# A change to a kernel

A Trainium2 kernel in Tile. Each change is traced through the code before it is run; then its result is given, and at the end why.

## The inputs

From the reference program:

~~~python
D_MODEL = 1024
BATCH = 1
SEQ = 512
DEPTH = 2
CTX_LEN = 256
GRID_W = 64
SSD_D_INNER = 2 * D_MODEL
SSD_HEADDIM = 64
SSD_HEADS = SSD_D_INNER // SSD_HEADDIM
SSD_GROUPS = 8
SSD_HPG = SSD_HEADS // SSD_GROUPS
SSD_STATE = 128
SSD_CONV = 5
SSD_CHUNK = 128
SSD_GN = SSD_GROUPS * SSD_STATE
XBC_WIDTH = SSD_D_INNER + 2 * SSD_GN
POOL_WIDTH = D_MODEL
POOL_WINDOWS = (2, 4, 8, 16)
POOL_GROUP = POOL_WIDTH // len(POOL_WINDOWS)
FFN_HIDDEN = -(-(8 * D_MODEL) // (3 * 256)) * 256
IN_COLS = SSD_D_INNER + XBC_WIDTH + 2 * SSD_HEADS + POOL_WIDTH + 2 * D_MODEL
IN_SPLITS = (SSD_D_INNER,
             SSD_D_INNER + XBC_WIDTH,
             SSD_D_INNER + XBC_WIDTH + 2 * SSD_HEADS,
             SSD_D_INNER + XBC_WIDTH + 2 * SSD_HEADS + POOL_WIDTH)
EPS = 1e-6
kernel_name = "hybrid_ssd_pool_dit_block"
_drawn_inputs = setup_inputs
def setup_inputs(seed: int = 0) -> dict:
    key = jax.random.key(seed)
    ks = jax.random.split(key, 24)
    f32 = jnp.float32
    def nrm(k, shape, scale):
        return jax.random.normal(k, shape, f32) * scale
    H = SSD_HEADS
    dt0 = jnp.exp(jax.random.uniform(ks[10], (DEPTH, 2, H), f32, minval=math.log(1e-3), maxval=math.log(1e-1)))
    return {
        "x": nrm(ks[0], (BATCH, SEQ, D_MODEL), 1.0),
        "c": nrm(ks[1], (BATCH, D_MODEL), 1.0),
        "ctx": nrm(ks[2], (BATCH, CTX_LEN, D_MODEL), 1.0),
        "c_ctx": nrm(ks[3], (D_MODEL,), 1.0),
        "w_ada": nrm(ks[4], (DEPTH, D_MODEL, 6 * D_MODEL), 0.5 * D_MODEL ** -0.5),
        "b_ada": nrm(ks[5], (DEPTH, 6 * D_MODEL), 0.02),
        "g_mix": 1.0 + nrm(ks[6], (DEPTH, D_MODEL), 0.05),
        "w_in": nrm(ks[7], (DEPTH, D_MODEL, IN_COLS), D_MODEL ** -0.5),
        "conv_w": nrm(ks[8], (DEPTH, SSD_CONV, XBC_WIDTH), SSD_CONV ** -0.5),
        "conv_b": nrm(ks[9], (DEPTH, XBC_WIDTH), 0.02),
        "dt_bias": dt0 + jnp.log(-jnp.expm1(-dt0)),
        "a_log": jnp.log(jax.random.uniform(ks[11], (DEPTH, 2, H), f32, minval=1.0, maxval=16.0)),
        "d_skip": 1.0 + nrm(ks[12], (DEPTH, 2, H), 0.05),
        "ssd_norm_w": 1.0 + nrm(ks[13], (DEPTH, SSD_D_INNER), 0.05),
        "w_ssd_out": nrm(ks[14], (DEPTH, SSD_D_INNER, D_MODEL), SSD_D_INNER ** -0.5),
        "pool_w": nrm(ks[15], (DEPTH, len(POOL_WINDOWS), POOL_GROUP, POOL_GROUP), POOL_GROUP ** -0.5),
        "pool_scale": 1.0 + nrm(ks[16], (DEPTH, POOL_WIDTH), 0.1),
        "w_pool_out": nrm(ks[17], (DEPTH, POOL_WIDTH, D_MODEL), POOL_WIDTH ** -0.5),
        "w_out": nrm(ks[18], (DEPTH, D_MODEL, D_MODEL), D_MODEL ** -0.5),
        "g_ffn": 1.0 + nrm(ks[19], (DEPTH, D_MODEL), 0.05),
        "w_gate_up": nrm(ks[20], (DEPTH, D_MODEL, 2 * FFN_HIDDEN), D_MODEL ** -0.5),
        "w_down": nrm(ks[21], (DEPTH, FFN_HIDDEN, D_MODEL), FFN_HIDDEN ** -0.5),
        "g_final": 1.0 + nrm(ks[22], (D_MODEL,), 0.05),
    }
def setup_inputs(seed=0):
    import zlib
    import numpy as np
    out = dict(_drawn_inputs(seed))
    spreads = {}
    factors = {'ctx': 8.0,
     'c_ctx': 6.357,
     'g_mix': 2.716,
     'conv_b': 8.0,
     'd_skip': 8.0,
     'ssd_norm_w': 4.934,
     'pool_scale': 2.696,
     'g_ffn': 2.734}
    for name, (base, spread) in spreads.items():
        noise = np.random.default_rng([zlib.crc32(name.encode()), seed]).standard_normal(out[name].shape)
        drawn = base * np.exp(spread * noise) if base else spread * noise
        out[name] = __import__('jax').numpy.asarray(drawn.astype(out[name].dtype))
    for name, factor in factors.items():
        out[name] = (out[name] * factor).astype(out[name].dtype)
    return out
~~~

## The kernel

This version passes the check below. Parts that the changes do not touch are left out, as marked.

~~~python
from contextlib import ExitStack
import numpy as np
import concourse.bass as bass
import concourse.tile as tile
from concourse import mybir
from concourse._compat import with_exitstack
F32 = mybir.dt.float32
F32R = mybir.dt.float32r
AF = mybir.ActivationFunctionType
ALU = mybir.AluOpType
PSUM = bass.MemoryType.PSUM
DRAM = bass.MemoryType.DRAM
P = 128
LAT, CTX = 512, 256
W = LAT + CTX
KT = 8
CO = 514
CW = CO + CTX
GROUPS = 8
EPS = 1e-6
HID = 2816
HT = HID // P
FPARTS = ((0, 8), (8, 8), (16, 6))
C_GMIX, C_GFFN, C_CW, C_CB, C_D0, C_D1 = 0, 8, 16, 176, 208, 224
C_SW, C_PS, C_BADA, C_DTB, C_ALOG, C_GFIN = 240, 256, 264, 312, 313, 377
NPK = 385
M_ID, M_LE, M_GE, M_GT, M_LT, M_ONE, M_MEAN, M_GMEAN = (i * P for i in range(8))
# ... lines 28 to 30 left out
SLOT = 2600.0
class _W:
    def __init__(self, k, src, n, lo):
        self.k, self.src, self.n, self.lo, self.t = k, src, n, lo, None
    def get(self):
        if self.t is None:
            self.t = self.k.load_w(self.src, self.n, self.lo)
        return self.t
class _K:
    def __init__(self, ctx, tc):
        self.tc, self.nc = tc, tc.nc
        self.uid = 0
        self.side, self.t = [], 0.0
        self.cst = ctx.enter_context(self.pool("cst", 1))
        self.wp = ctx.enter_context(self.pool("wp", 2))
        self.ps = ctx.enter_context(tc.tile_pool(name="ps", bufs=1, space=PSUM))
        self.dr = ctx.enter_context(tc.tile_pool(name="dr", bufs=1, space=DRAM))
    def pool(self, name, bufs, side="left"):
        return self.tc.tile_pool(name=name, bufs=bufs, side=side, reuse_waits="tile")
    def nm(self, s):
        self.uid += 1
        return f"{s}_{self.uid}"
    def tile(self, pool, tag, bufs, shape, dt=F32):
        return pool.tile(shape, dt, tag=tag, bufs=bufs, name=self.nm(tag))
    def psum(self, tag):
        return self.ps.tile([P, 512], F32, tag=tag, bufs={"pl": 2, "py": 2}.get(tag, 1), name=self.nm(tag))
    def dscr(self, name, shape):
        return self.dr.tile(shape, F32, tag=name, name=name)
    def load_w(self, src, n, lo_eng):
        nc = self.nc
        raw = self.tile(self.wp, "raw", 3, [P, 1024])
        nc.sync.dma_start(raw[:, :n], src)
        hi = self.tile(self.wp, "whi", 2, [P, 1024], F32R)
        lo = self.tile(self.wp, "wlo", 2, [P, 1024], F32R)
        nc.scalar.copy(hi[:, :n], raw[:, :n])
        e = nc.vector if lo_eng == "V" else nc.gpsimd
        e.tensor_tensor(lo[:, :n], raw[:, :n], hi[:, :n].bitcast(F32), op=ALU.subtract)
        return hi, lo
    def W(self, src, n=1024, lo="V"):
        return _W(self, src, n, lo)
    def tick(self):
        self.t = 0.0
        for g in list(self.side):
            if next(g, StopIteration) is StopIteration:
                self.side.remove(g)
    def drain(self):
        while self.side:
            self.tick()
    def mm3(self, o, w, off, act, c0, c1, first, last, m=P):
        T = self.nc.tensor
        hi, lo = w.get()
        wh, wl = hi[:, off:off + m], lo[:, off:off + m]
        ah, al = act
        T.matmul(o, wh, ah[:, c0:c1], start=first, stop=False)
        T.matmul(o, wl, ah[:, c0:c1], start=False, stop=False)
        T.matmul(o, wh, al[:, c0:c1], start=False, stop=last)
        self.t += 3 * (c1 - c0) / 2.37
        if self.t >= SLOT:
            self.tick()
    def run(self, items, nxt=None):
        for i, it in enumerate(items):
            it["w"].get()
            n = items[i + 1]["w"] if i + 1 < len(items) else nxt
            if n is not None:
                n.get()
            acts, m = it["acts"], it.get("m", P)
            offs = it.get("offs") or [k * m for k in range(len(acts))]
            for c0, c1 in it["rg"]:
                if c0 >= LAT:
                    o = self.psum("pc")[:m, :c1 - c0]
                else:
                    o = self.psum("pl")[:m, :c1 - c0]
                for k, a in enumerate(acts):
                    self.mm3(o, it["w"], offs[k], a, c0, c1, k == 0, k == len(acts) - 1, m)
                it["ev"](o, c0, c1)
FULL = ((0, LAT), (LAT, W))
LATR = ((0, LAT),)
CTXR = ((LAT, W),)
HALVES = (((0, 256),), ((256, 512),))
@with_exitstack
def tile_hybrid_ssd_pool_dit(ctx, tc, xin, cond, wada, pk, win, wdt, wso, wpw, wpo, wo, wgu, wdn,
                             masks, rcount, out):
    nc = tc.nc
    V, A, G, T = nc.vector, nc.scalar, nc.gpsimd, nc.tensor
    K = _K(ctx, tc)
    ctx.enter_context(tc.manual_schedule(engines={mybir.EngineType.PE}))
    cst = K.cst
    mk = cst.tile([P, 8 * P], F32, name="mk")
    nc.sync.dma_start(mk[:], masks)
    ident = mk[:, M_ID:M_ID + P]
    epst = cst.tile([P, 1], F32, name="epst")
    V.memset(epst[:], EPS)
    cnd = cst.tile([P, KT, 2], F32, name="cnd")
    nc.sync.dma_start(cnd[:], cond)
    scnd = cst.tile([P, KT, 32], F32, name="scnd")
# ... lines 126 to 128 left out
    for l in range(2):
        t = cst.tile([P, NPK], F32, name=f"pk{l}")
        nc.sync.dma_start(t[:], pk[l])
        pks.append(t)
        mods.append(cst.tile([P, 6, KT, 2], F32, name=f"mod{l}"))
        d = cst.tile([P, 16], F32, name=f"dsk{l}")
        G.tensor_tensor(d[:], t[:, C_D0:C_D0 + 16], t[:, C_D1:C_D1 + 16], op=ALU.add)
        dsk.append(d)
        a = cst.tile([P, 64], F32, name=f"aneg{l}")
# ... lines 138 to 141 left out
    def adaln_section(l, s, pool, bufs):
        acc = K.psum("py")[:, :256]
        for k in range(KT):
            for hf in range(2):
                w = K.tile(pool, "wada", bufs, [P, 512])
                c0 = s * 1024 + hf * 512
                nc.sync.dma_start(w[:], wada[l, k * P:(k + 1) * P, c0:c0 + 512])
                for q in range(2):
                    j = 2 * hf + q
                    T.matmul(acc[32 * j:32 * j + 32, :], scnd[:, k, :], w[:, q * 256:(q + 1) * 256],
                             start=k == 0, stop=k == KT - 1, tile_position=(0, 32 * j), skip_group_check=True)
                yield
        row = K.tile(pool, "adarow", 1, [P, 256])
        V.tensor_copy(row[:], acc)
        yield
        tp = K.psum("py")
        for h in range(2):
            T.transpose(tp[:, h * P:(h + 1) * P], row[:, h * P:(h + 1) * P], ident)
        m = mods[l][:, s]
        b = pks[l][:, C_BADA + s * KT:C_BADA + (s + 1) * KT]
        for h in range(2):
            V.tensor_tensor(m[:, h::2, :],
                            tp[:, h * P:(h + 1) * P].rearrange("p (j c) -> p j c", c=32)[:, :, 0:2],
                            b[:, h::2].unsqueeze(2).to_broadcast([P, 4, 2]), op=ALU.add)
        if s in scaled:
            g = pks[l][:, scaled[s]:scaled[s] + KT].unsqueeze(2).to_broadcast([P, KT, 2])
            V.scalar_tensor_tensor(m, m, 1.0, g, op0=ALU.add, op1=ALU.mult)
        yield
    def adaln(secs, pool, bufs):
        for l, s in secs:
            yield from adaln_section(l, s, pool, bufs)
    class Rms:
        def __init__(self, pool, c0, c1):
            self.pool, self.c0, self.c1, self.acc = pool, c0, c1, None
        def add(self, t):
            c0, c1 = self.c0, self.c1
            q = K.tile(self.pool, "tmp", 4, [P, W])
            A.activation(q[:, c0:c1], t[:, c0:c1], AF.Square)
            if self.acc is None:
                self.acc = q
            else:
                G.tensor_tensor(self.acc[:, c0:c1], self.acc[:, c0:c1], q[:, c0:c1], op=ALU.add)
        def fin(self, mask):
            c0, c1 = self.c0, self.c1
            r = K.tile(self.pool, "tmp", 4, [P, W])
            for a in range(c0, c1, 512):
                b = min(c1, a + 512)
                o = K.psum("pcb")[:, :b - a]
                T.matmul(o, mk[:, mask:mask + P], self.acc[:, a:b], start=True, stop=True)
                A.activation(r[:, a:b], o, AF.Ln, bias=epst[:])
            A.activation(r[:, c0:c1], r[:, c0:c1], AF.Exp, scale=-0.5)
            return r
    def norm_apply(rms, xt, acts, l, s, j):
        c0, c1 = rms.c0, rms.c1
        r = rms.fin(M_MEAN)
        for k in range(KT):
            t = K.tile(rms.pool, "tmp", 4, [P, W])
            hi, lo = acts[k]
            sh = mods[l][:, s, k, j:j + 1]
            V.scalar_tensor_tensor(t[:, c0:c1], xt[k][:, c0:c1], mods[l][:, s + 1, k, j:j + 1], r[:, c0:c1],
                                   op0=ALU.mult, op1=ALU.mult)
            A.activation(hi[:, c0:c1], t[:, c0:c1], AF.Identity, bias=sh)
            V.scalar_tensor_tensor(lo[:, c0:c1], t[:, c0:c1], sh, hi[:, c0:c1].bitcast(F32),
                                   op0=ALU.add, op1=ALU.subtract)
    def norm_gen(rms, *a):
        yield
        norm_apply(rms, *a)
    def pairs(pool, n=KT):
        return [(K.tile(pool, "h", 16, [P, W], F32R), K.tile(pool, "h", 16, [P, W], F32R)) for _ in range(n)]
    def split(t, hi, lo, n):
        A.copy(hi[:, :n], t[:, :n])
        V.tensor_tensor(lo[:, :n], t[:, :n], hi[:, :n].bitcast(F32), op=ALU.subtract)
    def pool_path(l, acts, cx, dp, first, nxt):
        n = W if cx else LAT
        rg = FULL if cx else LATR
        mdram, D = [], {}
        with K.pool(f"pp{l}", 2) as pp:
            if cx:
                K.side.append(adaln([(0, 2), (0, 4), (0, 3), (0, 5)], pp, 3))
            us = []
            for i in range(2):
                u = pp.tile([P, 912], F32, tag="pu", name=K.nm("pu"))
# ... lines 224 to 230 left out
            def u_item(i):
                gi = i // 2
                u, ul = us[i % 2]
                def ev(o, c0, c1):
                    if c0 == 0:
                        A.copy(ul[:, :, 8:72], o.rearrange("p (r w) -> p r w", w=64))
                    else:
                        A.copy(u[:, 648:904], o)
                    if c1 == n:
                        fin()
                def fin():
                    if gi not in rcs:
                        rcs[gi] = K.tile(pp, "rc", 2, [P, W])
                        nc.sync.dma_start(rcs[gi][:, :n], rcount[gi:gi + 1, :n].to_broadcast([P, n]))
                    rc = rcs[gi]
                    s = K.tile(pp, "sw", 2, [P, 912])
                    e = 912 if cx else 640
                    V.tensor_tensor(s[:, :e - 1], u[:, :e - 1], u[:, 1:e], op=ALU.add)
                    ln = e - 1
                    for st in range(1, gi + 1):
                        sh = 1 << st
                        ln -= sh
                        G.tensor_tensor(s[:, :ln], s[:, :ln], s[:, sh:sh + ln], op=ALU.add)
                    pm = K.tile(pp, "pm", 2, [P, W])
                    o = 8 - (1 << gi)
                    r3 = lambda t: t[:, :LAT].rearrange("p (r w) -> p r w", w=64)
                    V.tensor_tensor(r3(pm), s[:, :640].rearrange("p (r w) -> p r w", w=80)[:, :, o:o + 64], r3(rc),
                                    op=ALU.mult)
                    V.tensor_tensor(r3(pm), r3(pm), ul[:, :, 8:72], op=ALU.subtract)
                    if cx:
                        V.tensor_tensor(pm[:, LAT:], s[:, 640 + o:640 + o + CTX], rc[:, LAT:], op=ALU.mult)
                        V.tensor_tensor(pm[:, LAT:], pm[:, LAT:], u[:, 648:904], op=ALU.subtract)
                    pms[i] = (K.tile(pp, "pq", 20, [P, W], F32R), K.tile(pp, "pq", 20, [P, W], F32R))
                    split(pm, *pms[i], n)
                return dict(w=first if i == 0 and first else K.W(win[l, 48 + i]), acts=acts, rg=rg, ev=ev)
            pww = {}
            def pw_item(gi, ct):
# ... lines 268 to 272 left out
                def ev(o, c0, c1):
                    if c0 == 0:
                        qs[qi] = (K.tile(pp, "pq", 20, [P, W], F32R), K.tile(pp, "pq", 20, [P, W], F32R),
                                  K.tile(pp, "pm", 2, [P, W]))
                    hi, lo, t = qs[qi]
                    A.activation(t[:, c0:c1], o, AF.Copy, scale=pks[l][:, C_PS + qi:C_PS + qi + 1])
                    if c1 == n:
                        split(t, hi, lo, n)
                return dict(w=pww[r], acts=[pms[2 * gi], pms[2 * gi + 1]], offs=[base, base + P], rg=rg, ev=ev)
            def gp_item(c):
                def ev(o, c0, c1):
                    if c0 == 0:
                        ths[c] = K.tile(pp, "th", 3, [P, W])
                    A.activation(ths[c][:, c0:c1], o, AF.Tanh, scale=0.5)
                return dict(w=K.W(win[l, 64 + c]), acts=acts, rg=rg, ev=ev)
            def po_item(c):
                def ev(o, c0, c1):
                    th = ths[c]
                    V.scalar_tensor_tensor(th[:, c0:c1], th[:, c0:c1], 1.0, o, op0=ALU.add, op1=ALU.mult)
                    if c1 == n:
                        d = K.dscr(f"m{c}", [P, W])
                        nc.sync.dma_start(d[:, :n], th[:, :n])
                        mdram.append(d)
                return dict(w=K.W(wpo[l, c]), acts=[qs[k][:2] for k in range(KT)], rg=rg, ev=ev)
            def dt_item():
                def ev(o, c0, c1):
                    if c0 == 0:
                        D["tp"] = tc.tile_pool(name=f"dtmp{l}", bufs=1, reuse_waits="tile")
                        D["tpp"] = D["tp"].__enter__()
                        D["raw"] = D["tpp"].tile([64, W], F32, name=K.nm("dtraw"))
                    A.activation(D["raw"][:, c0:c1], o, AF.Identity, bias=pks[l][:64, C_DTB:C_DTB + 1])
                return dict(w=K.W(wdt[l], 512), acts=acts, m=64, rg=FULL, ev=ev)
# ... lines 305 to 319 left out
    def dt_gen(l, D, dp):
        tp = D["tpp"]
        raw = D["raw"]
# ... lines 323 to 326 left out
        v = tp.tile([P, 384], F32, name=K.nm("dtv"))
        V.tensor_copy(v[:], t[:, :384])
        e = tp.tile([P, 384], F32, name=K.nm("dte"))
# ... lines 330 to 332 left out
        q = tp.tile([P, 384], F32, name=K.nm("dtq"))
# ... lines 334 to 336 left out
        dt = dp.tile([P, 6, 64], F32, name=K.nm("dt"))
        V.scalar_tensor_tensor(dt[:].rearrange("p a b -> p (a b)"), v[:], 0.0, q[:], op0=ALU.max, op1=ALU.add)
        da = tp.tile([P, 2, 6, 32], F32, name=K.nm("da"))
# ... lines 340 to 343 left out
        for _ in range(5):
# ... lines 345 to 349 left out
        aj = dp.tile([P, 6, 64], F32, name=K.nm("aj"))
# ... lines 351 to 354 left out
        dec = dp.tile([P, 2, 6, 32], F32, name=K.nm("dec"))
# ... lines 356 to 359 left out
        wend = dp.tile([P, 6, 64], F32, name=K.nm("wend"))
# ... lines 361 to 367 left out
        ar = tp.tile([64, W], F32, name=K.nm("ar"))
# ... lines 369 to 374 left out
        V.tensor_copy(ar[:, LAT:], t2[:64, :CTX])
        A.activation(er[:], ar[:], AF.Exp)
        nc.sync.dma_start(arow[:].rearrange("c r t -> r c t"), ar[:].rearrange("r (c t) -> r c t", t=P))
        nc.sync.dma_start(erow[:], er[:])
        D.update(dt=dt, aj=aj, dec=dec, wend=wend, arow=arow, erow=erow)
    def ssd_gen(l, g, cvs, z, D, pool, yndram):
        full = l == 0
        n = W if full else LAT
        x, B, C = (cvs["x0"], cvs["x1"]), cvs["B"], cvs["C"]
        h0 = 4 * g
        off = lambda c: P * c if c < 4 else CO + P * (c - 4)
        tok, cs, wts, dst = {}, {}, {}, {}
        order = (4, 5, 0, 1, 2, 3)
        eorder = order if full else order[2:]
        y = []
        bank = {}
        dirs = {3: (1,), 0: (0,)}
        def s1(c):
            o = off(c)
            tr = K.psum("ptr")
            for i, s in enumerate((x[0], x[1], B)):
                T.transpose(tr[:, i * P:(i + 1) * P], s[:, o:o + P], ident)
            tk = K.tile(pool, "tok", 6, [P, 384])
            A.copy(tk[:], tr[:, :384])
            tok[c] = tk
            xw = K.tile(pool, "xw", 2, [P, 2, 4, 64])
            ds = dirs.get(c, (0, 1))
            d0, nd = ds[0], len(ds)
            G.tensor_tensor(xw[:, d0:d0 + nd],
                            tk[:, :256].rearrange("p (h q) -> p h q", h=4).unsqueeze(1).to_broadcast([P, nd, 4, 64]),
                            D["wend"][:, c, :].rearrange("p (d h) -> p d h", d=2)[:, d0:d0 + nd, h0:h0 + 4]
                            .unsqueeze(3).to_broadcast([P, nd, 4, 64]), op=ALU.mult)
            cs[c] = xw
        def step(d, dst_, src, c):
            t = K.tile(pool, "sct", 2, [P, 256])
            G.tensor_tensor(t[:].rearrange("p (h q) -> p h q", h=4),
                            cs[src][:, d, :].rearrange("p (h q) -> p h q", h=4),
                            D["dec"][:, d, c, h0:h0 + 4].unsqueeze(2).to_broadcast([P, 4, 64]), op=ALU.mult)
            V.tensor_tensor(cs[dst_][:, d, :], cs[dst_][:, d, :], t[:], op=ALU.add)
        def s2(c):
            ds = dirs.get(c, (0, 1))
            c0, c1 = ds[0] * 256, (ds[-1] + 1) * 256
            xw = cs[c]
            st = K.psum("pst")
            T.matmul(st[:, c0:c1], tok[c][:, 256:384], xw[:].rearrange("p d h q -> p (d h q)")[:, c0:c1],
                     start=True, stop=True)
            s_ = K.tile(pool, "cs", 6, [P, 2, 256])
            A.copy(s_[:].rearrange("p d q -> p (d q)")[:, c0:c1], st[:, c0:c1])
            cs[c] = s_
            if c == 5:
                step(0, 5, 4, 5)
                step(1, 4, 5, 4)
            elif c in (0, 1, 2):
                step(0, c, 5 if c == 0 else c - 1, c)
            elif c == 3:
                for b in (3, 2, 1):
                    step(1, b, 4 if b == 3 else b + 1, b)
        def cb(c):
            o = off(c)
            ab = K.tile(pool, "ab", 3, [P, 2, 4, P])
            for d in range(2):
                r0 = d * 32 + h0
                nc.sync.dma_start(ab[:, d], D["arow"][c:c + 1, r0:r0 + 4, :].to_broadcast([P, 4, P]))
            ajv = D["aj"][:, c, :].rearrange("p (d h) -> p d h", d=2)[:, :, h0:h0 + 4]
            G.tensor_tensor(ab[:], ab[:], ajv.unsqueeze(3).to_broadcast([P, 2, 4, P]), op=ALU.subtract)
            abf = ab[:].rearrange("p d h i -> p d (h i)")
            V.tensor_tensor(abf[:, 0], abf[:, 0], abf[:, 1], op=ALU.min)
            A.activation(abf[:, 0], abf[:, 0], AF.Exp)
            tr = K.psum("pcb")
            T.matmul(tr[:, :P], B[:, o:o + P], C[:, o:o + P], start=True, stop=True)
            cm = K.tile(pool, "cbm", 2, [P, 2, P])
            V.tensor_tensor(cm[:], tr[:, :P].unsqueeze(1).to_broadcast([P, 2, P]),
                            mk[:, M_LE:M_LE + 2 * P].rearrange("p (a b) -> p a b", a=2), op=ALU.mult)
            wt = K.tile(pool, "wt", 3, [P, 4, P])
            for h in range(4):
                A.activation(wt[:, h], cm[:, 0], AF.Copy, scale=D["dt"][:, c, h0 + h:h0 + h + 1])
            for h in range(4):
                V.scalar_tensor_tensor(wt[:, h], cm[:, 1], D["dt"][:, c, 32 + h0 + h:33 + h0 + h],
                                       wt[:, h], op0=ALU.mult, op1=ALU.add)
            V.tensor_tensor(wt[:], wt[:], ab[:, 0], op=ALU.mult)
            wts[c] = wt
        def intra(c):
            if c == 4:
                bank["c"] = K.psum("py")
            if c == 0:
                bank[0], bank[1] = K.psum("py"), K.psum("py")
            for pr in range(2):
                o = (bank[pr][:, c * P:(c + 1) * P] if c < 4 else
                     bank["c"][:, pr * 256 + (c - 4) * P:pr * 256 + (c - 3) * P])
                for q in range(2):
                    h = 2 * pr + q
                    T.matmul(o[q * 64:(q + 1) * 64, :], tok[c][:, h * 64:(h + 1) * 64],
                             wts[c][:, h], start=True, stop=True, tile_position=(0, 64 * q), skip_group_check=True)
            if c in (3, 5):
                for pr in range(2):
                    if len(y) < 2:
                        y.append(K.tile(pool, "y", 2, [P, W]))
# ... lines 472 to 479 left out
        def inter(pr, d):
            ea = K.tile(pool, "ea", 2, [P, W])
            for q in range(2):
                r = d * 32 + h0 + 2 * pr + q
                nc.sync.dma_start(ea[q * 64:(q + 1) * 64, :n], D["erow"][r:r + 1, :n].to_broadcast([64, n]))
            yb = K.psum("py")
            for c in range(4):
                T.matmul(yb[:, c * P:(c + 1) * P], cs[sin[d][c]][:, d, pr * P:(pr + 1) * P],
                         C[:, c * P:(c + 1) * P], start=True, stop=True)
            V.tensor_tensor(ea[:, :LAT], ea[:, :LAT], yb[:], op=ALU.mult)
            G.tensor_tensor(y[pr][:, :LAT], y[pr][:, :LAT], ea[:, :LAT], op=ALU.add)
            if full:
                c = 5 if d == 0 else 4
                yb = K.psum("pcb")
                T.matmul(yb[:, :P], cs[sin[d][c]][:, d, pr * P:(pr + 1) * P],
                         C[:, off(c):off(c) + P], start=True, stop=True)
                V.tensor_tensor(ea[:, c * P:(c + 1) * P], ea[:, c * P:(c + 1) * P], yb[:, :P], op=ALU.mult)
                G.tensor_tensor(y[pr][:, c * P:(c + 1) * P], y[pr][:, c * P:(c + 1) * P],
                                ea[:, c * P:(c + 1) * P], op=ALU.add)
        lag = 3
        nE = len(eorder)
        sh = 0 if full else 2
        for t in range(3 + sh + nE + lag):
            if t < 6:
                s1(order[t])
            if 2 <= t < 8:
                s2(order[t - 2])
            i = t - 2 - sh
            if 0 <= i < nE:
                cb(eorder[i])
            i -= lag
            if 0 <= i < nE:
                intra(eorder[i])
            yield
        for pr in range(2):
            for d in range(2):
                inter(pr, d)
                yield
        rms = Rms(pool, 0, n)
        for pr in range(2):
            V.tensor_tensor(y[pr][:, :n], y[pr][:, :n], z[pr][:, :n], op=ALU.mult)
            rms.add(y[pr])
        yield
        yield
        r = rms.fin(M_GMEAN)
        for pr in range(2):
            i = 2 * g + pr
            V.scalar_tensor_tensor(y[pr][:, :n], y[pr][:, :n], pks[l][:, C_SW + i:C_SW + i + 1], r[:, :n],
                                   op0=ALU.mult, op1=ALU.mult)
            hi, lo = K.tile(pool, "yr", 2, [P, W], F32R), K.tile(pool, "yr", 2, [P, W], F32R)
            split(y[pr], hi, lo, n)
            dh, dl = K.dscr(f"ynh{i}", [P, W]), K.dscr(f"ynl{i}", [P, W])
            nc.sync.dma_start(dh[:, :n], hi[:, :n].bitcast(F32))
            nc.sync.dma_start(dl[:, :n], lo[:, :n].bitcast(F32))
            yndram.append((dh, dl))
    def final_gen(rms, xt):
        yield
        r = rms.fin(M_MEAN)
        c0, c1 = rms.c0, rms.c1
        for k in range(KT):
            V.scalar_tensor_tensor(xt[k][:, c0:c1], xt[k][:, c0:c1], pks[1][:, C_GFIN + k:C_GFIN + k + 1],
                                   r[:, c0:c1], op0=ALU.mult, op1=ALU.mult)
            nc.sync.dma_start(out[k * P:(k + 1) * P, c0:c1], xt[k][:, c0:c1])
    xd = [K.dscr(f"xs{k}", [P, W]) for k in range(KT)]
    def x_tiles(pool):
        return [K.tile(pool, "x", 8, [P, W]) for _ in range(KT)]
    hpool = K.pool("h0", 16, "right")
    hp = hpool.__enter__()
    h1 = pairs(hp)
    with K.pool("s0", 2) as sp:
        ada = adaln([(0, 1), (0, 0)], sp, 16)
        for _ in ada:
            pass
        xt = x_tiles(sp)
        rl, rc_ = Rms(sp, 0, LAT), Rms(sp, LAT, W)
        for k in range(KT):
            nc.sync.dma_start(xt[k][:], xin[k * P:(k + 1) * P, :])
        for k in range(KT):
            rl.add(xt[k])
        norm_apply(rl, xt, h1, 0, 0, 0)
        for k in range(KT):
            rc_.add(xt[k])
        norm_apply(rc_, xt, h1, 0, 0, 1)
    first = None
    for l in range(2):
        cx = l == 0
        n = W if cx else LAT
        rg = FULL if cx else LATR
        with K.pool(f"dp{l}", 1) as dp:
            w0 = K.W(win[l, 16 + 16])
            mdram, D = pool_path(l, h1, cx, dp, first, w0)
            gdram, yndram = [], []
            with K.pool(f"sd{l}", 2) as sd:
                ups = []
                for i in range(2):
                    u = sd.tile([P, 774], F32, tag="up", bufs=2, name=K.nm("up"))
                    for c0 in (0, 514, 772):
                        G.memset(u[:, c0:c0 + 2], 0.0)
                    ups.append(u)
                cnt = [0]
                def conv_item(ci, key, out_, w=None, lo="V"):
                    r = FULL if (cx or key != "C") else LATR
                    def ev(o, c0, c1):
                        if c0 == 0:
                            out_["u"] = ups[cnt[0] % 2]
                            cnt[0] += 1
                        u = out_["u"]
                        A.copy(u[:, 2:514] if c0 == 0 else u[:, 516:772], o)
                        if c1 != r[-1][1]:
                            return
                        e = CW if len(r) == 2 else LAT
                        t = K.tile(sd, "cv", 7, [P, CW])
                        cw = lambda i: pks[l][:, C_CW + i * 32 + ci:C_CW + i * 32 + ci + 1]
                        G.tensor_scalar(t[:, :e], u[:, 2:2 + e], cw(2), pks[l][:, C_CB + ci:C_CB + ci + 1],
                                        op0=ALU.mult, op1=ALU.add)
                        for i in (0, 1, 3, 4):
                            V.scalar_tensor_tensor(t[:, :e], u[:, i:i + e], cw(i), t[:, :e],
                                                   op0=ALU.mult, op1=ALU.add)
                        A.activation(t[:, :e], t[:, :e], AF.Silu)
                        out_[key] = t
                    return dict(w=w or K.W(win[l, 16 + ci], lo=lo), acts=h1, rg=r, ev=ev)
                def z_item(ci, zs):
                    def ev(o, c0, c1):
                        if c0 == 0:
                            zs.append(K.tile(sd, "z", 2, [P, W]))
                        A.activation(zs[-1][:, c0:c1], o, AF.Silu)
                    return dict(w=K.W(win[l, ci], lo="G"), acts=h1, rg=rg, ev=ev)
                def gate_item(c):
                    st = {}
                    def ev(o, c0, c1):
                        if c0 == 0:
                            st["t"] = K.tile(sd, "tmp", 4, [P, W])
                        A.activation(st["t"][:, c0:c1], o, AF.Tanh, scale=0.5)
                        if c1 == n:
                            d = K.dscr(f"g{c}", [P, W])
                            nc.sync.dma_start(d[:, :n], st["t"][:, :n])
                            gdram.append(d)
                    return dict(w=K.W(win[l, 56 + c]), acts=h1, rg=rg, ev=ev)
                def a_items(g, o, w=None):
                    return [conv_item(16 + g, "B", o, w), conv_item(2 * g, "x0", o, lo="G"),
                            conv_item(2 * g + 1, "x1", o), conv_item(24 + g, "C", o, lo="G")]
                cur = {}
                its = [a_items(0, cur, w0)]
                outs = [cur]
                zs = [[] for _ in range(GROUPS)]
                for g in range(GROUPS):
                    o = {}
                    outs.append(o)
                    its.append((a_items(g + 1, o) if g + 1 < GROUPS else []) +
                               [z_item(2 * g + i, zs[g]) for i in range(2)] +
                               ([gate_item(c) for c in range(KT)] if g + 1 == GROUPS else []))
                wn = K.W(wso[l, 0, 0])
                for j, it in enumerate(its):
                    if j > 0:
                        K.side.append(ssd_gen(l, j - 1, outs[j - 1], zs[j - 1], D, sd, yndram))
                    K.run(it, its[j + 1][0]["w"] if j + 1 < len(its) else wn)
                K.drain()
        qpool = K.pool(f"q{l}", 16, "left" if l == 0 else "right")
        qp = qpool.__enter__()
        with K.pool(f"ff{l}", 2) as sp:
            def loadyn(pool, i0):
                r = pairs(pool)
                for c0, c1 in rg:
                    for i in range(8):
                        for j in range(2):
                            nc.sync.dma_start(r[i][j][:, c0:c1].bitcast(F32), yndram[i0 + i][j][:, c0:c1])
                return r
# ... lines 647 to 649 left out
            def so0_item(c, w=None):
                def ev(o, c0, c1):
                    if c0 == 0:
                        p1[c] = K.tile(sp, "x", 8, [P, W])
                    A.copy(p1[c][:, c0:c1], o)
                return dict(w=w or K.W(wso[l, c, 0]), acts=yn0, rg=rg, ev=ev)
            merged = []
            def so1_item(c):
                def ev(o, c0, c1):
                    V.tensor_tensor(p1[c][:, c0:c1], p1[c][:, c0:c1], o, op=ALU.add)
                    if c1 < n:
                        return
                    th = K.tile(sp, "th", 2, [P, W])
                    nc.sync.dma_start(th[:, :n], gdram[c][:, :n])
                    m = K.tile(sp, "mt", 2, [P, W])
                    nc.sync.dma_start(m[:, :n], mdram[c][:, :n])
                    V.scalar_tensor_tensor(th[:, :n], th[:, :n], 1.0, p1[c][:, :n], op0=ALU.add, op1=ALU.mult)
                    G.tensor_tensor(th[:, :n], th[:, :n], m[:, :n], op=ALU.add)
                    hi, lo = pairs(hp, 1)[0]
                    A.activation(hi[:, :n], th[:, :n], AF.Copy, scale=0.5)
                    V.scalar_tensor_tensor(lo[:, :n], th[:, :n], 0.5, hi[:, :n].bitcast(F32),
                                           op0=ALU.mult, op1=ALU.subtract)
                    merged.append((hi, lo))
                return dict(w=K.W(wso[l, c, 1]), acts=yn1, rg=rg, ev=ev)
            xt = []
            def resid(c, s, o, c0, c1):
                j = 0 if c0 < LAT else 1
                V.scalar_tensor_tensor(xt[c][:, c0:c1], o, mods[l][:, s, c, j:j + 1], xt[c][:, c0:c1],
                                       op0=ALU.mult, op1=ALU.add)
            def wo_item(c, r, rms, w=None):
                def ev(o, c0, c1):
                    resid(c, 2, o, c0, c1)
                    rms.add(xt[c])
                return dict(w=w or K.W(wo[l, c]), acts=merged, rg=r, ev=ev)
            splits = (LATR, CTXR) if cx else HALVES
            nw = K.W(wo[l, 0])
            K.run([so0_item(c, wn if c == 0 else None) for c in range(KT)] + [so1_item(c) for c in range(KT)], nw)
            for k in range(KT):
                xt.append(K.tile(sp, "x", 8, [P, W]))
                nc.sync.dma_start(xt[k][:, :n], xin[k * P:(k + 1) * P, :n] if l == 0 else xd[k][:, :n])
            h2 = pairs(qp)
            rmss = [Rms(sp, *r[0]) for r in splits]
            gw0 = K.W(wgu[l, 0])
            for i, r in enumerate(splits):
                nw2 = K.W(wo[l, 0]) if i == 0 else gw0
                K.run([wo_item(c, r, rmss[i], nw if c == 0 else None) for c in range(KT)], nw2)
                nw = nw2
                K.side.append(norm_gen(rmss[i], xt, h2, l, 3, 0 if r[0][0] < LAT else 1))
            if l == 0:
                K.side.append(adaln([(1, s) for s in (1, 0, 2, 4, 3, 5)], sp, 3))
            gus, act = {}, {}
            def gu_items(i, r, w=None):
                def ev_a(o, c0, c1):
                    if c0 == r[0][0]:
                        gus[i] = K.tile(sp, "th", 2, [P, W])
                    A.activation(gus[i][:, c0:c1], o, AF.Silu)
                def ev_b(o, c0, c1):
                    sa = gus[i]
                    if i not in act:
                        act[i] = pairs(hp, 1)[0]
                    hi, lo = act[i]
                    V.tensor_tensor(sa[:, c0:c1], sa[:, c0:c1], o, op=ALU.mult)
                    if c1 == r[-1][1]:
                        a, b = r[0][0], c1
                        A.copy(hi[:, a:b], sa[:, a:b])
                        V.tensor_tensor(lo[:, a:b], sa[:, a:b], hi[:, a:b].bitcast(F32), op=ALU.subtract)
                return [dict(w=w or K.W(wgu[l, i]), acts=h2, rg=r, ev=ev_a),
                        dict(w=K.W(wgu[l, HT + i]), acts=h2, rg=r, ev=ev_b)]
            def dn_item(p, c, r, rms):
                f0, fn = FPARTS[p]
                def ev(o, c0, c1):
                    resid(c, 5, o, c0, c1)
                    if rms:
                        rms.add(xt[c])
                return dict(w=K.W(wdn[l, c, :, f0 * P:(f0 + fn) * P], fn * P),
                            acts=[act[k] for k in range(f0, f0 + fn)], rg=r, ev=ev)
            for p, (f0, fn) in enumerate(FPARTS):
                its = []
                i0 = f0
                if p == 0:
                    for j, r in enumerate(splits):
                        for i in range(2):
                            its += gu_items(i, r, gw0 if i == 0 and j == 0 else None)
                    i0 = 2
                for i in range(i0, f0 + fn):
                    its += gu_items(i, rg)
                K.run(its)
                if p < 2:
                    K.run([dn_item(p, c, rg, None) for c in range(KT)])
                else:
                    rmss = [Rms(sp, *r[0]) for r in splits]
                    if l == 0:
                        h1 = pairs(qp)
                        first = K.W(win[1, 48])
                    for i, r in enumerate(splits):
                        K.run([dn_item(p, c, r, rmss[i]) for c in range(KT)], first if l == 0 and i == 1 else None)
                        if l == 0:
                            K.side.append(norm_gen(rmss[i], xt, h1, 1, 0, i))
                        else:
                            K.side.append(final_gen(rmss[i], xt))
                        if i == 0 and l == 0:
                            for k in range(KT):
                                nc.sync.dma_start(xd[k][:, :LAT], xt[k][:, :LAT])
                    K.drain()
        hpool.__exit__(None, None, None)
        hpool, hp = qpool, qp
    hpool.__exit__(None, None, None)
_ORDER = ["xin", "cond", "wada", "pk", "win", "wdt", "wso", "wpw", "wpo", "wo", "wgu", "wdn", "masks", "rcount"]
def _tiles(w):
    k, n = w.shape
    return np.ascontiguousarray(w.reshape(k // P, P, n // P, P).transpose(2, 1, 0, 3).reshape(n // P, P, k))
def _pc(v):
    return v.reshape(-1, P).T
def _pack(i):
# ... lines 764 to 774 left out
        for d, c0 in enumerate((C_D0, C_D1)):
# ... lines 776 to 790 left out
    f["wo"] = np.stack([_tiles(i["w_out"][l]) for l in range(2)])
    f["wgu"] = np.stack([_tiles(i["w_gate_up"][l]) for l in range(2)])
    f["wdn"] = np.stack([_tiles(i["w_down"][l]) for l in range(2)])
# ... lines 794 to 798 left out
    for gi, kk in enumerate((2, 4, 8, 16)):
        for c0, reps, ln in ((0, 8, 64), (LAT, 1, CTX)):
            t = np.arange(ln)
            cnt = np.clip(t + kk // 2, 0, ln) - np.clip(t - kk // 2, 0, ln)
            rc[gi, c0:c0 + reps * ln] = np.tile(1.0 / cnt, reps)
    f["rcount"] = rc
    return {k: np.ascontiguousarray(v) for k, v in f.items()}
def kernel(**inputs):
# ... lines 807 to 811 left out
    for name in _ORDER:
        a = packed[name]
        arrays[f"in_{name}"] = a
        args.append(nc.dram_tensor(f"in_{name}", a.shape, mybir.dt.from_np(a.dtype), kind="ExternalInput").ap())
    args.append(nc.dram_tensor("out_0", (1024, LAT), F32, kind="ExternalOutput").ap())
# ... lines 817 to 822 left out
~~~

## The check

Each version is built for the chip and then run in the instruction-level simulator with its race detector on. The run must end, and the outputs must be finite and agree with the reference within bounds. A version can fail by a data race, a semaphore race, a deadlock, NaN or inf, wrong values, a read of memory that it has not written, or a refusal by the build. The simulator fills memory that was never written with NaN and refuses most reads of bytes that still belong to an earlier tile. Tile gives a tile its slot at its first write; tiles of one tag take their slots in the order in which the code first writes them, while other ready work may be reordered; a deadlock over slots is found when the kernel is built.

## Change 1, to the kernel above

~~~diff
--- before.py
+++ after.py
@@ -62,9 +62,10 @@
         nc.sync.dma_start(raw[:, :n], src)
         hi = self.tile(self.wp, "whi", 2, [P, 1024], F32R)
         lo = self.tile(self.wp, "wlo", 2, [P, 1024], F32R)
-        nc.scalar.copy(hi[:, :n], raw[:, :n])
-        e = nc.vector if lo_eng == "V" else nc.gpsimd
-        e.tensor_tensor(lo[:, :n], raw[:, :n], hi[:, :n].bitcast(F32), op=ALU.subtract)
+        with self.tc.high_priority():
+            nc.scalar.copy(hi[:, :n], raw[:, :n])
+            e = nc.vector if lo_eng == "V" else nc.gpsimd
+            e.tensor_tensor(lo[:, :n], raw[:, :n], hi[:, :n].bitcast(F32), op=ALU.subtract)
         return hi, lo
     def W(self, src, n=1024, lo="V"):
         return _W(self, src, n, lo)
@@ -171,8 +172,9 @@
         for l, s in secs:
             yield from adaln_section(l, s, pool, bufs)
     class Rms:
-        def __init__(self, pool, c0, c1):
-            self.pool, self.c0, self.c1, self.acc = pool, c0, c1, None
+        def __init__(self, pool, c0, c1, eng=V):
+            self.pool, self.c0, self.c1, self.acc, self.eng = pool, c0, c1, None, eng
+            self.r = None
         def add(self, t):
             c0, c1 = self.c0, self.c1
             q = K.tile(self.pool, "tmp", 4, [P, W])
@@ -180,20 +182,27 @@
             if self.acc is None:
                 self.acc = q
             else:
-                G.tensor_tensor(self.acc[:, c0:c1], self.acc[:, c0:c1], q[:, c0:c1], op=ALU.add)
-        def fin(self, mask):
+                self.eng.tensor_tensor(self.acc[:, c0:c1], self.acc[:, c0:c1], q[:, c0:c1], op=ALU.add)
+        def fin(self, mask, early=False):
             c0, c1 = self.c0, self.c1
             r = K.tile(self.pool, "tmp", 4, [P, W])
+            self.r = r
             for a in range(c0, c1, 512):
                 b = min(c1, a + 512)
                 o = K.psum("pcb")[:, :b - a]
                 T.matmul(o, mk[:, mask:mask + P], self.acc[:, a:b], start=True, stop=True)
-                A.activation(r[:, a:b], o, AF.Ln, bias=epst[:])
-            A.activation(r[:, c0:c1], r[:, c0:c1], AF.Exp, scale=-0.5)
-            return r
+                ld = A.preload_act_table_set("natural_log_exp_and_others")
+                tc.keep_in_program_order(ld)
+                with tc.issue_after(ld.ins):
+                    A.activation(r[:, a:b], o, AF.Ln, bias=epst[:])
+                A.activation(r[:, a:b], r[:, a:b], AF.Exp, scale=-0.5)
+                yield
     def norm_apply(rms, xt, acts, l, s, j):
         c0, c1 = rms.c0, rms.c1
-        r = rms.fin(M_MEAN)
+        if rms.r is None:
+            for _ in rms.fin(M_MEAN):
+                pass
+        r = rms.r
         for k in range(KT):
             t = K.tile(rms.pool, "tmp", 4, [P, W])
             hi, lo = acts[k]
@@ -394,8 +403,12 @@
             tr = K.psum("ptr")
             for i, s in enumerate((x[0], x[1], B)):
                 T.transpose(tr[:, i * P:(i + 1) * P], s[:, o:o + P], ident)
-            tk = K.tile(pool, "tok", 6, [P, 384])
-            A.copy(tk[:], tr[:, :384])
+            f = full or c < 4
+            if f:
+                T.matmul(tr[:, 384:512], B[:, o:o + P], C[:, o:o + P], start=True, stop=True)
+            e = 512 if f else 384
+            tk = K.tile(pool, "tok", 6, [P, 512])
+            A.copy(tk[:, :e], tr[:, :e])
             tok[c] = tk
             xw = K.tile(pool, "xw", 2, [P, 2, 4, 64])
             ds = dirs.get(c, (0, 1))
@@ -430,7 +443,6 @@
                 for b in (3, 2, 1):
                     step(1, b, 4 if b == 3 else b + 1, b)
         def cb(c):
-            o = off(c)
             ab = K.tile(pool, "ab", 3, [P, 2, 4, P])
             for d in range(2):
                 r0 = d * 32 + h0
@@ -440,10 +452,8 @@
             abf = ab[:].rearrange("p d h i -> p d (h i)")
             V.tensor_tensor(abf[:, 0], abf[:, 0], abf[:, 1], op=ALU.min)
             A.activation(abf[:, 0], abf[:, 0], AF.Exp)
-            tr = K.psum("pcb")
-            T.matmul(tr[:, :P], B[:, o:o + P], C[:, o:o + P], start=True, stop=True)
             cm = K.tile(pool, "cbm", 2, [P, 2, P])
-            V.tensor_tensor(cm[:], tr[:, :P].unsqueeze(1).to_broadcast([P, 2, P]),
+            G.tensor_tensor(cm[:], tok[c][:, 384:512].unsqueeze(1).to_broadcast([P, 2, P]),
                             mk[:, M_LE:M_LE + 2 * P].rearrange("p (a b) -> p a b", a=2), op=ALU.mult)
             wt = K.tile(pool, "wt", 3, [P, 4, P])
             for h in range(4):
@@ -499,12 +509,12 @@
         lag = 3
         nE = len(eorder)
         sh = 0 if full else 2
-        for t in range(3 + sh + nE + lag):
+        for t in range(max(8, 1 + sh + nE + lag)):
             if t < 6:
                 s1(order[t])
             if 2 <= t < 8:
                 s2(order[t - 2])
-            i = t - 2 - sh
+            i = t - 1 - sh
             if 0 <= i < nE:
                 cb(eorder[i])
             i -= lag
@@ -515,13 +525,14 @@
             for d in range(2):
                 inter(pr, d)
                 yield
-        rms = Rms(pool, 0, n)
+        rms = Rms(pool, 0, n, G)
         for pr in range(2):
             V.tensor_tensor(y[pr][:, :n], y[pr][:, :n], z[pr][:, :n], op=ALU.mult)
             rms.add(y[pr])
         yield
         yield
-        r = rms.fin(M_GMEAN)
+        yield from rms.fin(M_GMEAN)
+        r = rms.r
         for pr in range(2):
             i = 2 * g + pr
             V.scalar_tensor_tensor(y[pr][:, :n], y[pr][:, :n], pks[l][:, C_SW + i:C_SW + i + 1], r[:, :n],
@@ -534,7 +545,9 @@
             yndram.append((dh, dl))
     def final_gen(rms, xt):
         yield
-        r = rms.fin(M_MEAN)
+        for _ in rms.fin(M_MEAN):
+            pass
+        r = rms.r
         c0, c1 = rms.c0, rms.c1
         for k in range(KT):
             V.scalar_tensor_tensor(xt[k][:, c0:c1], xt[k][:, c0:c1], pks[1][:, C_GFIN + k:C_GFIN + k + 1],
@@ -547,18 +560,19 @@
     hp = hpool.__enter__()
     h1 = pairs(hp)
     with K.pool("s0", 2) as sp:
-        ada = adaln([(0, 1), (0, 0)], sp, 16)
-        for _ in ada:
-            pass
         xt = x_tiles(sp)
         rl, rc_ = Rms(sp, 0, LAT), Rms(sp, LAT, W)
         for k in range(KT):
             nc.sync.dma_start(xt[k][:], xin[k * P:(k + 1) * P, :])
-        for k in range(KT):
-            rl.add(xt[k])
+        for r_ in (rl, rc_):
+            for k in range(KT):
+                r_.add(xt[k])
+        for r_ in (rl, rc_):
+            for _ in r_.fin(M_MEAN):
+                pass
+        for _ in adaln([(0, 1), (0, 0)], sp, 16):
+            pass
         norm_apply(rl, xt, h1, 0, 0, 0)
-        for k in range(KT):
-            rc_.add(xt[k])
         norm_apply(rc_, xt, h1, 0, 0, 1)
     first = None
     for l in range(2):
@@ -616,8 +630,8 @@
                             gdram.append(d)
                     return dict(w=K.W(win[l, 56 + c]), acts=h1, rg=rg, ev=ev)
                 def a_items(g, o, w=None):
-                    return [conv_item(16 + g, "B", o, w), conv_item(2 * g, "x0", o, lo="G"),
-                            conv_item(2 * g + 1, "x1", o), conv_item(24 + g, "C", o, lo="G")]
+                    return [conv_item(16 + g, "B", o, w), conv_item(24 + g, "C", o, lo="G"),
+                            conv_item(2 * g, "x0", o), conv_item(2 * g + 1, "x1", o, lo="G")]
                 cur = {}
                 its = [a_items(0, cur, w0)]
                 outs = [cur]
@@ -680,7 +694,7 @@
                 def ev(o, c0, c1):
                     resid(c, 2, o, c0, c1)
                     rms.add(xt[c])
-                return dict(w=w or K.W(wo[l, c]), acts=merged, rg=r, ev=ev)
+                return dict(w=w or K.W(wo[l, c], lo="V" if r is splits[0] else "G"), acts=merged, rg=r, ev=ev)
             splits = (LATR, CTXR) if cx else HALVES
             nw = K.W(wo[l, 0])
             K.run([so0_item(c, wn if c == 0 else None) for c in range(KT)] + [so1_item(c) for c in range(KT)], nw)
@@ -689,16 +703,16 @@
                 nc.sync.dma_start(xt[k][:, :n], xin[k * P:(k + 1) * P, :n] if l == 0 else xd[k][:, :n])
             h2 = pairs(qp)
             rmss = [Rms(sp, *r[0]) for r in splits]
-            gw0 = K.W(wgu[l, 0])
+            gw0 = K.W(wgu[l, 0], lo="G")
             for i, r in enumerate(splits):
-                nw2 = K.W(wo[l, 0]) if i == 0 else gw0
+                nw2 = K.W(wo[l, 0], lo="G") if i == 0 else gw0
                 K.run([wo_item(c, r, rmss[i], nw if c == 0 else None) for c in range(KT)], nw2)
                 nw = nw2
                 K.side.append(norm_gen(rmss[i], xt, h2, l, 3, 0 if r[0][0] < LAT else 1))
             if l == 0:
                 K.side.append(adaln([(1, s) for s in (1, 0, 2, 4, 3, 5)], sp, 3))
             gus, act = {}, {}
-            def gu_items(i, r, w=None):
+            def gu_items(i, r, w=None, lo="V"):
                 def ev_a(o, c0, c1):
                     if c0 == r[0][0]:
                         gus[i] = K.tile(sp, "th", 2, [P, W])
@@ -713,15 +727,15 @@
                         a, b = r[0][0], c1
                         A.copy(hi[:, a:b], sa[:, a:b])
                         V.tensor_tensor(lo[:, a:b], sa[:, a:b], hi[:, a:b].bitcast(F32), op=ALU.subtract)
-                return [dict(w=w or K.W(wgu[l, i]), acts=h2, rg=r, ev=ev_a),
-                        dict(w=K.W(wgu[l, HT + i]), acts=h2, rg=r, ev=ev_b)]
+                return [dict(w=w or K.W(wgu[l, i], lo=lo), acts=h2, rg=r, ev=ev_a),
+                        dict(w=K.W(wgu[l, HT + i], lo=lo), acts=h2, rg=r, ev=ev_b)]
             def dn_item(p, c, r, rms):
                 f0, fn = FPARTS[p]
                 def ev(o, c0, c1):
                     resid(c, 5, o, c0, c1)
                     if rms:
                         rms.add(xt[c])
-                return dict(w=K.W(wdn[l, c, :, f0 * P:(f0 + fn) * P], fn * P),
+                return dict(w=K.W(wdn[l, c, :, f0 * P:(f0 + fn) * P], fn * P, "G" if r is splits[1] else "V"),
                             acts=[act[k] for k in range(f0, f0 + fn)], rg=r, ev=ev)
             for p, (f0, fn) in enumerate(FPARTS):
                 its = []
@@ -729,7 +743,7 @@
                 if p == 0:
                     for j, r in enumerate(splits):
                         for i in range(2):
-                            its += gu_items(i, r, gw0 if i == 0 and j == 0 else None)
+                            its += gu_items(i, r, gw0 if i == 0 and j == 0 else None, "G")
                     i0 = 2
                 for i in range(i0, f0 + fn):
                     its += gu_items(i, rg)
~~~

### Trace

1. The diff, hunk by hunk.
- `load_w`: hi/lo split under `high_priority`; tags `whi`, `wlo`.
- `Rms`: engine chosen per object; `fin` becomes a generator with one yield per 512-column range and a table preload; `norm_apply` consumes it.
- `s1`: B·C product goes to `tr[:, 384:512]`; `tok` grows from 384 to 512 columns.
- `cb`: no `pcb` matmul; `cm` is formed on G from `tok`.
- `ssd_gen` loop: `max(8, 1 + sh + nE + lag)` trips, `cb` one trip earlier.
- Tail: `yield from rms.fin(M_GMEAN)`, accumulator on G; `final_gen` consumes `fin`.
- s0: statistics before adaln.
- `a_items`: order B, C, x0, x1.
- `wo`, `gu`, `dn` items: engine of the lo split.

2. `load_w`. Does priority break a dependency? hi is written from raw and lo reads both. Data dependencies still order them, and the G form uses only SBUF operands. Closed.

3. Bank `ptr`. Three transposes fill columns 0..383, and the B·C matmul fills 384..511 with `start=True`. The Trainium skill's PSUM page says that `first_mm` clears bits over the bank but leaves the data. Nothing in the bank accumulates, so the three transposes survive. The copy follows all four. In layer 1, C holds 512 columns and `f` is true only for c<4, so the highest column read is 511. `cb` there runs only on c in 0..3. The G operands `tok` and `mk` are SBUF. Closed.

4. SBUF sum per partition, padded to 32 bytes.
- cst: 4096+32+64+1024+3136+768+128+512 = 9760.
- wp: 7·4096 = 28672. Pool h: 16·3072 = 49152. dp: 4·1536 = 6144.
- sd: up 6208, cv 7·3104 = 21728, z 6144, tmp 12288, tok 12288, xw 4096, sct 2048, cs 12288, ab 12288, cbm 2048, wt 6144, y, ea and yr 18432, in all 116000.
- Total 209728, against about 208 KiB. That leaves about 3,100 bytes. The hidden lines of `dt_gen` and `intra` could hold a further tile, which is not guessed at. The printed sum fits.

5. `cb` timing. With nE=6 and sh=0, `cb(eorder[i])` runs at t=i+1 and `s1` of that chunk at t=i, so `tok` is written first. Layer 1: `cb(0)` at t=3, `s1(0)` at t=2. `s2` ends at t=7, inside 10 trips. The last `intra` is at t=9, i=5. The fourth `wt` waits for `intra` of the first, traced in the same trip, and no PE instruction of `cb` stands in between. Closed.

6. `cv`, 7 slots, new order. B of group g takes a slot left by C, x0 or x1 of g-2, of which C is read last, by the fourth `inter`, on the generator's 14th advance. In layer 1 that is at least 144/10, so 14 ticks later (units as in step 8). The order holds. x1 of g needs B of g-1, last read on advance 6, while x1 is the fourth item. The C item in layer 1 reads `u` only up to column 515, whose zeros stand. Closed.

7. The shorter loop moves the z read. On which advance is `z[pr][:, :n]` read? Layer 0 has 10 trips (advances 1 to 10) and four `inter` (11 to 14), so advance 15 runs `V.tensor_tensor(y[pr][:, :n], y[pr][:, :n], z[pr][:, :n], op=ALU.mult)`. Before the change there were 12 trips, so this was advance 17.

8. When is z written? `its[j]` holds four convs and two `z_item`s, and `ssd_gen(j-1)` is appended just before that run. One advance comes per tick. An `mm3` adds 648.1 for 512 columns and 324.05 for 256; with 324.05 as the unit, that is 2 and 1. Eight units give 2592.4, below `SLOT = 2600.0`, so a tick needs 9 units and then resets to 0. Each layer-0 item is eight 2s, then eight 1s.
- Carry 0: ticks after the 5th LAT and 3rd CTX step, leaving 5.
- Carry 5 gives 3 ticks, leaving 1; carry 1 gives 2, leaving 7; carry 7 gives 3, leaving 3.
- Carry 3: LAT steps 3 and 8, 2 ticks, leaving 8.
- Carry 8: LAT steps 1 and 6, CTX step 5, 3 ticks, leaving 3.
- Carries 2, 4 and 6 go to 7, 8 and 1.
Every start falls into the cycle 3, 8, 3. Six items there give 15 ticks.

9. Where does the 15th fall? If a group starts with carry 3, the second z item starts with carry 8 and the 15th tick comes at its 5th CTX `mm3`. That is before `it["ev"](o, c0, c1)` for CTX. `z[1]` exists with columns 0..511, but 512..767 have no write yet, while `n` is 768. The read is traced before the write, so Tile only orders the later write behind it. If a group starts with carry 8, the tick comes at the 8th LAT step, before `zs.append`, and `z[1]` would be an index error while tracing. Carry 0 entering `its[0]`, as after a drain of live side work, runs 5, 1, 7, 3, so `its[1]` starts with carry 3. The end of `pool_path` is left out, so the phase is not proven, but both phases are faulty. Under the old count the read came at tick 17, after both evs.

10. Layer 1: the items total 120 units; with a carry of at most 8 that is at most 14 ticks, so z is whole by advance 15. Only layer 0 fails.

11. `fin` and s0. In s0 the `tmp` tiles that stay live are each range's accumulator and then its result, two of 4; an accumulator is freed after its matmul, before `norm_apply` asks for `t`. `r` is written over c0..c1 in pieces. The behaviour of the table preload is not in the skill. The lo-engine changes keep their operands in SBUF.

12. Weighing. The early z read depends on no run-time schedule: the tick count fixes it during tracing. The likelier phase reads z's context columns before any write, either unwritten bytes or an earlier tile's. The other phase would stop the build, and for unwritten bytes NaN would be the consequence if the read itself were let through. The forecast is a failure by a read of memory not yet written.

Verdict before the run: it reads memory that it has not written, or goes out of bounds (chance of passing: 7 in 100).

### Result

The version read memory that it had not written, or went out of bounds.

~~~text
RuntimeError: Attempt to read data for sbuf tensor z_544_3466 (id: 433) accessed memory that's potentially conflicting with
  - th_364_2145 (line 54, id: 308)
~~~

## Trying a fix

Steps 8 and 9 found it. Tile z_544_3466 (id 433) is read over columns 512 to 767 on advance 15; the bytes there belong to th_364_2145 (id 308, line 54). The repair must put the z read on advance 16 or later, without lengthening the chunk loop.

~~~diff
--- before.py
+++ after.py
@@ -526,4 +526,5 @@
                 inter(pr, d)
                 yield
+        yield
         rms = Rms(pool, 0, n, G)
         for pr in range(2):
~~~

A layer-0 group gives exactly 15 ticks from carry 3 or 8, so advance 16 falls in the next run, after both z evs. The tail now ends on advance 20; the next generator first asks for y on its sixth, tick 21, so two y slots suffice. The readers of cv, tok and cs do not move, and no space is added. The build already passed; a later fault hidden by this stop is the remaining risk. Chance of passing: 88 in 100.

The patched version passed the check.

The run confirms that one more advance before the z read satisfies the check; the patched version was not run on a chip. The `yield` cures the order by tick count rather than by tying the read to the write of z. It gives up one of the two advances that the shorter loop saved. Waiting in `ssd_gen` until the second z item has been evicted would not depend on the count.

## Why change 1 failed

Deciding rule: Tile orders a read behind the writes traced before it; a write traced later is only held behind the read. That order comes from the code, and the refusal of bytes of an earlier tile comes from the stated check. In the kernel before the change, the two extra trips of the chunk loop protected this read.

On a chip. The harm would be real, though it was not run: the read precedes the write in the traced program, so stale bytes would multiply the context part of `y`.

The trace in hindsight. Steps 7 to 9 decided it, and their counts hold: 12 and 10 trips, and 15 ticks for a group that starts on carry 3 or 8. Step 10's 120 units plus 8 give at most 14 ticks, so layer 1 is safe at this count. Step 9 left the phase open because the end of `pool_path` is left out. The message settles it, since the kernel was built and a read was refused, where the other phase would have been an index error. Step 12 called this phase only likelier, and that held. Steps 4 and 11 leaned on hidden lines or on the table preload; the patched version leaves both alone and passed, which settles them for the check.

To carry over. When a generator advanced by a work counter loses trips, count its ticks against the items that produce its inputs, down to the column range, because a tile read before its write is traced gets no wait for that write.
